# A change to a kernel

A Trainium2 kernel in Tile for eight cores. Each change is traced through the code before it is run; then its result is given, and at the end why.

## The inputs

From the reference program:

~~~python
D_MODEL = 1024
BATCH = 1
SEQ = 1024
DEPTH = 1
HEAD_DIM = 64
N_HEADS_A = 8
N_HEADS_B = 8
N_KV_B = 2
GQA_GROUP = N_HEADS_B // N_KV_B
D_A = N_HEADS_A * HEAD_DIM
D_B = N_HEADS_B * HEAD_DIM
D_KV_B = N_KV_B * HEAD_DIM
D_MIX = D_A + D_B
SPLITS = (D_A, 2 * D_A, 3 * D_A, 4 * D_A, 4 * D_A + D_B, 4 * D_A + D_B + D_KV_B, 4 * D_A + D_B + 2 * D_KV_B)
D_IN = 4 * D_A + 2 * D_B + 2 * D_KV_B
DIL_PATTERNS = ((128, 1), (512, 4), (2048, 16))
BLOCK = 128
GRID_W = 64
ROPE_THETA = 10000.0
N_BUCKETS = 32
MAX_DISTANCE = 1024
PLE_DIM = 256
EPS = 1e-6
NEG_INF = -1e30
kernel_name = "hybrid_dilated_gqa2drope_encoder_layer"
_drawn_inputs = setup_float32
def setup_float32(seed: int = 0) -> dict:
    key = jax.random.key(0)
    ks = jax.random.split(key, 13)
    f32 = jnp.float32
    x = jax.random.normal(ks[0], (BATCH, SEQ, D_MODEL), f32)
    p = jax.random.normal(ks[1], (DEPTH, BATCH, SEQ, PLE_DIM), f32)
    ln_g = 1.0 + 0.02 * jax.random.normal(ks[2], (DEPTH, D_MODEL), f32)
    w_in = jax.random.normal(ks[3], (DEPTH, D_MODEL, D_IN), f32) * D_MODEL ** -0.5
    qn_a = 1.0 + 0.02 * jax.random.normal(ks[4], (DEPTH, HEAD_DIM), f32)
    kn_a = 1.0 + 0.02 * jax.random.normal(ks[5], (DEPTH, HEAD_DIM), f32)
    qn_b = 1.0 + 0.02 * jax.random.normal(ks[6], (DEPTH, HEAD_DIM), f32)
    kn_b = 1.0 + 0.02 * jax.random.normal(ks[7], (DEPTH, HEAD_DIM), f32)
    w_out = jax.random.normal(ks[8], (DEPTH, D_MIX, D_MODEL), f32) * D_MIX ** -0.5
    w_ple = jax.random.normal(ks[9], (DEPTH, PLE_DIM, D_MODEL), f32) * PLE_DIM ** -0.5
    w_pgate = jax.random.normal(ks[10], (DEPTH, D_MODEL, D_MODEL), f32) * D_MODEL ** -0.5
    rel_bias = 0.5 * jax.random.normal(ks[11], (N_BUCKETS, N_HEADS_A), f32)
    return {"x": x, "p": p, "ln_g": ln_g, "w_in": w_in, "qn_a": qn_a, "kn_a": kn_a,
            "qn_b": qn_b, "kn_b": kn_b, "w_out": w_out, "w_ple": w_ple,
            "w_pgate": w_pgate, "rel_bias": rel_bias}
def setup_float32(seed=0):
    import zlib
    import numpy as np
    out = dict(_drawn_inputs(seed))
    spreads = {}
    factors = {'ln_g': 8.0,
     'qn_a': 8.0,
     'kn_a': 8.0,
     'qn_b': 8.0,
     'kn_b': 8.0,
     'rel_bias': 2.916,
     'p': 3.567,
     'w_ple': 3.582,
     'w_pgate': 5.101}
    for name, (base, spread) in spreads.items():
        noise = np.random.default_rng([zlib.crc32(name.encode()), seed]).standard_normal(out[name].shape)
        drawn = base * np.exp(spread * noise) if base else spread * noise
        out[name] = __import__('jax').numpy.asarray(drawn.astype(out[name].dtype))
    for name, factor in factors.items():
        out[name] = (out[name] * factor).astype(out[name].dtype)
    return out
def setup_inputs():
    return {k: jnp.asarray(v).astype(jnp.bfloat16) for k, v in setup_float32(0).items()}
~~~

## The kernel

This version passes the check below.

~~~python
import math
import numpy as np
from concourse import mybir, bass
from concourse.kernels.custom_comms.mesh import tile_mesh_alltoall_device, tile_mesh_allgather_device
F = mybir.ActivationFunctionType
A = mybir.AluOpType
X = mybir.AxisListType
ET = mybir.EngineType
BF = mybir.dt.bfloat16
FH = mybir.dt.float16
F32 = mybir.dt.float32
CORES = ("core_a", "core_b", "hbm")
EPS = 1e-6
MASK = -60000.0
GROUPS = [list(range(8))]
def input_shard_spec():
    return {"rel_bias": (None, CORES)}
def _bucket(rel):
    n = np.abs(rel)
    nf = np.maximum(n, 8).astype(np.float32)
    large = 8 + (np.log(nf / np.float32(8)) / np.float32(math.log(1024 / 8)) * np.float32(8)).astype(np.int32)
    large = np.minimum(large, 15)
    return np.where(rel > 0, 16, 0) + np.where(n < 8, n, large)
def _bias_const():
    o = np.zeros((33, 4, 512), np.float32)
    i = np.arange(512) - 255
    for s in range(4):
        d = i if s < 2 else -i
        if s % 2 == 0:
            c = (np.abs(d) <= 64).astype(int)
        else:
            c = (np.abs(d) <= 64).astype(int) + (d % 4 == 0)
            d = 4 * d
        o[_bucket(d), s, np.arange(512)] = 1.0
        o[32, s] = np.where(c > 0, np.log(np.maximum(c, 1)), MASK)
    return o.reshape(33, 2048).astype(np.float16)
def _rope_const():
    n = 16
    inv = (10000.0 ** (-np.arange(n, dtype=np.float32) / n)).astype(np.float32)
    t = np.arange(1024)
    ang = np.concatenate([(t // 64)[:, None] * inv, (t % 64)[:, None] * inv], -1).astype(np.float32)
    out = np.stack([np.cos(ang), np.sin(ang)], 1)
    return out.reshape(8, 128, 2, 32).transpose(1, 2, 0, 3).reshape(128, 512).astype(np.float16)
def kernel(tc, ins, outs):
    nc = tc.nc
    pid = nc.sync.partition_id()
    pidv = nc.vector.partition_id()
    x = ins["x"][0]
    w = ins["w_in"][0]
    V, S, G, T = nc.vector, nc.scalar, nc.gpsimd, nc.tensor
    eye = np.eye(128, dtype=np.float32)
    ident_c = nc.inline_tensor(np.concatenate([eye, eye[::-1]], 1).astype(np.float16), name="ident_c")
    rope_c = nc.inline_tensor(_rope_const(), name="rope_c")
    bias_c = nc.inline_tensor(_bias_const(), name="bias_c")
    bvec_d = nc.dram_tensor("bvec_d", [4, 512], FH)
    v_d = nc.dram_tensor("v_d", [1024, 65], FH)
    with tc.sbuf_pool(name="cst", bufs=1) as cst, tc.sbuf_pool(name="wk", bufs=2) as wk, \
            tc.psum_pool(name="pA", bufs=3) as pA, tc.psum_pool(name="pS", bufs=2) as pS, \
            tc.manual_schedule(engines={ET.PE, ET.Activation, ET.DVE, ET.SP}):
        def big():
            return pA.tile([128, 1024], F32, name="a")
        idj = cst.tile([128, 256], FH, name="idj")
        ident, anti = idj[:, 0:128], idj[:, 128:256]
        gl = cst.tile([8, 128], BF, name="gl")
        xT = cst.tile([128, 2, 8, 512], BF, name="xT")
        wraw = cst.tile([128, 8, 8, 64], BF, name="wraw")
        wv = w.rearrange("(k p) n -> p k n", p=128)
        pidq = pid // 4
        wsrc = [pid * 64, pid * 64 + 2048, pid * 64 + 512, pidq * 64 + 2560,
                pid * 64 + 1024, pid * 64 + 1536, pidq * 64 + 2688, pid * 64 + 2816]
        def load_w(c):
            ks = slice(4 * c, 4 * c + 4)
            for j, off in enumerate(wsrc):
                nc.sync.dma_start(out=wraw[:, ks, j, :], in_=wv[:, ks, bass.ds(off, 64)])
        def load_x(h, k):
            nc.sync.dma_start_transpose(out=xT[:, h, k, :], in_=x[h * 512:(h + 1) * 512, k * 128:(k + 1) * 128])
        nc.sync.dma_start(out=gl[:], in_=ins["ln_g"][0].rearrange("(k p) -> k p", p=128))
        nc.sync.dma_start(out=idj[:], in_=ident_c[:])
        for c in range(2):
            for k in range(4 * c, 4 * c + 4):
                load_x(0, k)
            load_w(c)
        for k in range(8):
            load_x(1, k)
        rope = cst.tile([128, 2, 8, 32], FH, name="rope")
        G.dma_start(out=rope[:].rearrange("p a b c -> p (a b c)"), in_=rope_c[:])
        gbc = cst.tile([128, 2, 64], BF, name="gbc")
        G.dma_start(out=gbc[:, 0, :], in_=ins["qn_b"][0:1, :].broadcast_to([128, 64]))
        G.dma_start(out=gbc[:, 1, :], in_=ins["kn_b"][0:1, :].broadcast_to([128, 64]))
        ga2 = cst.tile([64, 2], BF, name="ga2")
        G.dma_start(out=ga2[:, 0:1], in_=ins["qn_a"][0:1, :].rearrange("a d -> d a"))
        G.dma_start(out=ga2[:, 1:2], in_=ins["kn_a"][0:1, :].rearrange("a d -> d a"))
        rbb = cst.tile([32, 1], BF, name="rbb")
        G.dma_start(out=rbb[:], in_=ins["rel_bias"][:, :])
        bias_s = cst.tile([33, 2048], FH, name="bias_s")
        G.dma_start(out=bias_s[:], in_=bias_c[:])
        wz = cst.tile([128, 512], BF, name="wz")
        V.memset(wz[:], 0.0)
        warm = big()
        for i in range(10):
            T.matmul(warm[:, 0:512], wz[:, 0:128], wz[:], start=True, stop=True)
        identb = cst.tile([128, 128], BF, name="identb")
        V.tensor_copy(identb[:], ident)
        lg = cst.tile([128, 8], F32, name="lg")
        lgp = pS.tile([128, 8], BF, name="s")
        T.transpose(lgp[:], gl[:], identb[0:8, 0:8])
        V.tensor_copy(lg[:], lgp[:])
        gsc = cst.tile([128, 2, 64], F32, name="gsc")
        G.tensor_scalar(gsc[:, 0, :], gbc[:, 0, :], 0.125, None, A.mult)
        G.tensor_copy(gsc[:, 1, :], gbc[:, 1, :])
        gsw = cst.tile([128, 2, 64], F32, name="gsw")
        gv = gsc[:].rearrange("p a (b c) -> p (a b) c", c=2)
        gw = gsw[:].rearrange("p a (b c) -> p (a b) c", c=2)
        G.tensor_scalar(gw[:, :, 0:1], gv[:, :, 1:2], -1.0, None, A.mult)
        G.tensor_copy(gw[:, :, 1:2], gv[:, :, 0:1])
        RC = cst.tile([128, 8, 2, 64], FH, name="RC")
        RS = cst.tile([128, 8, 2, 64], FH, name="RS")
        for j in range(2):
            for c in range(2):
                for dst, tb, gg in ((RC, 0, gsc), (RS, 1, gsw)):
                    d = dst[:, :, j, :].rearrange("p t (d c) -> p t d c", c=2)[:, :, :, c]
                    g1 = gg[:, j:j + 1, :].rearrange("p o (d c) -> p o d c", c=2)[:, :, :, c]
                    G.tensor_tensor(d, rope[:, tb], g1.broadcast_to([128, 8, 32]), A.mult)
        qA = cst.tile([128, 1024], FH, name="qA")
        kA = cst.tile([128, 1024], FH, name="kA")
        qB = cst.tile([128, 1024], FH, name="qB")
        kB = cst.tile([128, 1024], FH, name="kB")
        vg = cst.tile([128, 8, 2, 130], FH, name="vg")
        for t in (qA, kA):
            G.memset(t[64:128, :], 0.0)
        for t in (qB, kB):
            G.memset(t[0:64, :], 0.0)
        G.memset(kA[64:65, :], 1.0)
        G.memset(kB[0:1, :], 1.0)
        G.memset(vg[:, :, :, 64:65], 1.0)
        wt = cst.tile([128, 8, 512], FH, name="wt")
        sqx = cst.tile([128, 8, 512], BF, name="sqx")
        ones = cst.tile([128, 1], BF, name="ones")
        V.memset(ones[:], 1.0)
        msx = cst.tile([128, 8], F32, name="msx")
        epx = cst.tile([128, 8], F32, name="epx")
        rt = cst.tile([128, 4, 10], F32, name="rt")
        ssq = cst.tile([128, 8, 4], F32, name="ssq")
        qk = cst.tile([128, 8, 4, 64], FH, name="qk")
        pj = [None] * 4
        def proj(t, k):
            for u in range(2):
                i = 2 * t + u
                T.matmul(pj[t][:, u * 512:(u + 1) * 512], xT[:, i // 4, k, (i % 4) * 128:(i % 4) * 128 + 128], wt[:, k, :],
                         start=(k == 0), stop=(k == 7))
        def rowstat(h):
            mp = pS.tile([128, 4], F32, name="s")
            for i in range(4):
                for k in range(8):
                    T.matmul(mp[:, i:i + 1], sqx[:, k, i * 128:(i + 1) * 128], ones[:], start=(k == 0), stop=(k == 7))
            hs = slice(4 * h, 4 * h + 4)
            V.tensor_scalar(msx[:, hs], mp[:], 1.0 / 1024, EPS, A.mult, A.add)
            V.tensor_scalar(epx[:, hs], msx[:, hs], EPS, None, A.mult)
        def s1(t):
            sq = wk.tile([128, 2, 256], F32, name="sq")
            S.activation(sq[:], pj[t][:].rearrange("p (u c) -> p u c", u=2)[:, :, 0:256], F.Square)
            return sq
        def s2(t, sq):
            sl = slice(2 * t, 2 * t + 2)
            V.tensor_reduce(ssq[:, sl, :], sq[:].rearrange("p u (h d) -> p u h d", d=64), X.X, A.add)
            V.scalar_tensor_tensor(rt[:, t, 0:8].rearrange("p (u h) -> p u h", u=2), ssq[:, sl, :], 1.0 / 64,
                                   epx[:, sl].unsqueeze(2).broadcast_to([128, 2, 4]), A.mult, A.add)
            V.tensor_copy(rt[:, t, 8:10], msx[:, sl])
            S.activation(rt[:, t, :], rt[:, t, :], F.Sqrt)
            V.reciprocal(rt[:, t, :], rt[:, t, :])
        def s3(t):
            sl = slice(2 * t, 2 * t + 2)
            V.tensor_tensor(qk[:, sl].rearrange("p u h d -> p u (h d)").rearrange("p u (h d) -> p u h d", d=64),
                            pj[t][:].rearrange("p (u c) -> p u c", u=2)[:, :, 0:256].rearrange("p u (h d) -> p u h d", d=64),
                            rt[:, t, 0:8].rearrange("p (u h) -> p u h", u=2).unsqueeze(3).broadcast_to([128, 2, 4, 64]), A.mult)
            for u in range(2):
                i = 2 * t + u
                S.activation(vg[:, i].rearrange("p b (j d) -> p (b j) d", d=65)[:, :, 0:64],
                             pj[t][:, u * 512 + 256:(u + 1) * 512].rearrange("p (b d) -> p b d", d=64), F.Copy,
                             scale=rt[:, t, 8 + u:9 + u])
            qb = qk[:, sl].rearrange("p u (j b) d -> p u j b d", b=2)[:, :, :, 1, :]
            t1 = wk.tile([128, 2, 2, 64], FH, name="t1")
            t2 = wk.tile([128, 2, 2, 64], FH, name="t2")
            V.tensor_tensor(t1[:], qb, RC[:, sl], A.mult)
            for u in range(2):
                i = 2 * t + u
                qs = qk[:, i].rearrange("p (j b) (d c) -> p j b d c", b=2, c=2)[:, :, 1]
                t2v = t2[:, u].rearrange("p j (d c) -> p j d c", c=2)
                rsv = RS[:, i].rearrange("p j (d c) -> p j d c", c=2)
                for c in range(2):
                    V.tensor_tensor(t2v[:, :, :, c], qs[:, :, :, 1 - c], rsv[:, :, :, c], A.mult)
            V.tensor_tensor(qb, t1[:], t2[:], A.add)
        def s4(t):
            for j, (dA, dB) in enumerate(((qA, qB), (kA, kB))):
                tp = pS.tile([128, 256], FH, name="s")
                for u in range(2):
                    T.transpose(tp[:, u * 128:(u + 1) * 128], qk[:, 2 * t + u, 2 * j:2 * j + 2].rearrange("p b d -> p (b d)"), ident)
                cs = slice(t * 256, (t + 1) * 256)
                if j == 0:
                    V.tensor_scalar(dA[0:64, cs], tp[0:64, :], gA[:], None, A.mult)
                else:
                    V.tensor_copy(dA[0:64, cs], tp[0:64, :])
                S.copy(dB[64:128, cs], tp[64:128, :])
        pj[0] = big()
        pj[1] = big()
        for k in range(8):
            V.tensor_scalar(wt[:, k, :], wraw[:, k].rearrange("p a b -> p (a b)"), lg[:, k:k + 1], None, A.mult)
            S.activation(sqx[:, k, :], xT[:, 0, k, :], F.Square)
            proj(0, k)
            proj(1, k)
        gA = cst.tile([64, 1], F32, name="gA")
        V.scalar_tensor_tensor(gA[:], ga2[:, 0:1], 0.125, ga2[:, 1:2], A.mult, A.mult)
        rb = cst.tile([33, 1], FH, name="rb")
        V.memset(rb[:], 1.0)
        V.tensor_copy(rb[0:32, :], rbb[:])
        rowstat(0)
        sq0 = s1(0)
        sq1 = s1(1)
        pj[2] = big()
        for k in range(8):
            proj(2, k)
        s2(0, sq0)
        s3(0)
        s2(1, sq1)
        for k in range(8):
            S.activation(sqx[:, k, :], xT[:, 1, k, :], F.Square)
        s3(1)
        pj[3] = big()
        for k in range(8):
            proj(3, k)
        rowstat(1)
        s4(0)
        s4(1)
        sq2 = s1(2)
        s2(2, sq2)
        s3(2)
        sq3 = s1(3)
        s2(3, sq3)
        s3(3)
        brow = cst.tile([1, 2048], FH, name="brow")
        for j in range(2):
            bp = big()
            for h in range(2):
                T.matmul(bp[0:1, h * 512:(h + 1) * 512], rb[:], bias_s[:, j * 1024 + h * 512:j * 1024 + (h + 1) * 512], start=True, stop=True)
            S.copy(brow[:, j * 1024:(j + 1) * 1024], bp[0:1, :])
        nc.sync.dma_start(out=bvec_d[:].rearrange("a b -> (a b)").unsqueeze(0), in_=brow[:])
        strips = cst.tile([128, 4, 384], FH, name="strips")
        bsrc = bvec_d[0:1, 0:384]
        nc.sync.dma_start(out=strips[:], in_=bass.AP(bsrc.tensor, bsrc.offset, [[1, 128], [512, 4], [1, 384]]))
        s4(2)
        s4(3)
        nc.sync.dma_start(out=v_d[:].rearrange("(i p) c -> p i c", p=128), in_=vg[:, :, 0, 0:65])
        vcl = cst.tile([128, 2, 4, 65], FH, name="vcl")
        nc.sync.dma_start(out=vcl[:].rearrange("p g r c -> p g (r c)"), in_=v_d[:].rearrange("(g p r) c -> p g (r c)", g=2, r=4))
        wo = cst.tile([128, 8, 1024], BF, name="wo")
        nc.sync.dma_start(out=wo[0:64], in_=ins["w_out"][0, 0:512].rearrange("(k p) n -> p k n", p=64))
        nc.sync.dma_start(out=wo[64:128], in_=ins["w_out"][0, 512:1024].rearrange("(k p) n -> p k n", p=64))
        wp = cst.tile([128, 2, 1024], BF, name="wp")
        nc.sync.dma_start(out=wp[:], in_=ins["w_ple"][0].rearrange("(k p) n -> p k n", p=128))
        pr = cst.tile([128, 256], BF, name="pr")
        for h in range(2):
            nc.sync.dma_start(out=pr[h * 64:(h + 1) * 64, :], in_=ins["p"][0, 0, bass.ds(pid * 64 + h * 512, 64), :])
        wg = cst.tile([128, 8, 1024], BF, name="wg")
        nc.sync.dma_start(out=wg[:], in_=ins["w_pgate"][0].rearrange("(k p) n -> p k n", p=128))
        sg = cst.tile([128, 8, 2, 64], FH, name="sg")
        mA = cst.tile([128, 2, 8], FH, name="mA")
        mB = cst.tile([128, 8], FH, name="mB")
        m23 = cst.tile([1, 1024], F32, name="m23")
        y = cst.tile([128, 8, 2, 64], BF, name="y")
        yT = cst.tile([128, 8, 128], BF, name="yT")
        rden = cst.tile([128, 2, 8], F32, name="rden")
        PA = cst.tile([128, 2, 8, 256], FH, name="PA")
        accs = cst.tile([65, 1024], BF, name="accs")
        def window(i):
            return min(max(128 * i - 64, 0), 768)
        def units(pat, g):
            out = []
            for n in range(4):
                i = 4 * g + n
                if pat == 0:
                    s = window(i)
                    out.append((slice(128 * i, 128 * i + 128), slice(s, s + 256), s - 128 * i + 128))
                else:
                    r, h = i // 2, i % 2
                    out.append((slice(r + 512 * h, r + 512 * h + 509, 4), slice(r, r + 1021, 4), 128 - 128 * h))
            return out
        def band(pat, g, rev, lhs, rhs, kk):
            sp = big()
            us = units(pat, g)
            for b in range(2):
                x0, x1 = us[2 * b][2], us[2 * b + 1][2]
                st = strips[:, 2 * rev + pat, x0:x0 + 256]
                st = bass.AP(st.tensor, st.offset, [list(st.ap[0]), [x1 - x0, 2], [1, 256]])
                T.matmul(sp[:, b * 512:(b + 1) * 512], anti, st, start=True, stop=False, skip_group_check=True)
                for n in (2 * b, 2 * b + 1):
                    T.matmul(sp[:, n * 256:(n + 1) * 256], lhs[0:kk, us[n][0]], rhs[0:kk, us[n][1]], start=False,
                             stop=(n % 2 == 1), skip_group_check=True)
            return sp
        def a_p1(pat, g):
            sp = band(pat, g, 0, qA, kA, 64)
            V.tensor_reduce(mA[:, pat, 4 * g:4 * g + 4], sp[:].rearrange("p (a b) -> p a b", a=4), X.X, A.max)
        def a_p2(pat, g):
            sp = band(pat, g, 1, kA, qA, 128)
            S.activation(PA[:, pat, 4 * g:4 * g + 4, :].rearrange("p a b -> p (a b)"), sp[:], F.Exp)
        def m_row(dst, cols):
            for n in range(cols.shape[1]):
                T.matmul(dst[:, n * 128:(n + 1) * 128], cols[:, n:n + 1], ident, start=True, stop=True)
        def b_p1(i):
            sp = big()
            for h in range(2):
                T.matmul(sp[:, h * 512:(h + 1) * 512], qB[64:128, i * 128:(i + 1) * 128], kB[64:128, h * 512:(h + 1) * 512], start=True, stop=True)
            V.tensor_reduce(mB[:, i:i + 1], sp[:], X.X, A.max)
        def b_row(h):
            mp = pS.tile([1, 512], F32, name="s")
            m_row(mp, mB[:, 4 * h:4 * h + 4])
            S.mul(qB[0:1, h * 512:(h + 1) * 512], mp[:], -1.0)
        def b_p2(h, P, jj):
            sp = big()
            for u in range(2):
                j = 2 * jj + u
                T.matmul(sp[:, u * 512:(u + 1) * 512], kB[:, j * 128:(j + 1) * 128], qB[:, h * 512:(h + 1) * 512], start=True, stop=True)
            S.activation(P[:, 2 * jj:2 * jj + 2, :].rearrange("p a b -> p (a b)"), sp[:], F.Exp)
        def finish(b, h, po):
            r4 = rden[:, b, 4 * h:4 * h + 4]
            V.tensor_scalar(r4, po[:, :, 64:65].rearrange("p a b -> p (a b)"), 2.0, None, A.mult)
            V.reciprocal(r4, r4)
            for n in range(4):
                i = 4 * h + n
                V.scalar_tensor_tensor(y[:, i, b, :], po[:, n, 0:64], rden[:, b, i:i + 1], sg[:, i, b, :], A.mult, A.mult)
        def b_pv(h, P):
            po = pS.tile([128, 4, 65], F32, name="s")
            for n in range(4):
                for j in range(8):
                    T.matmul(po[:, n, :], P[:, j, n * 128:(n + 1) * 128], vg[:, j, 1, 0:65], start=(j == 0), stop=(j == 7))
            finish(1, h, po)
        def a_pv():
            acc = big()
            started = set()
            def mm(c0, c1, step, lhsT, rhs):
                bank = c0 // 512
                T.matmul(acc[0:65, c0:c1:step], lhsT, rhs, start=(bank not in started), stop=True, skip_group_check=True)
                started.add(bank)
            for i in range(8):
                r, g = i // 2, i % 2
                for b in range(2):
                    mm(512 * b + r, 512 * b + r + 509, 4, vcl[:, g, r, :], PA[:, 1, i, b * 128:(b + 1) * 128])
            for j in range(8):
                s = window(j)
                cuts = [s] + [c for c in (512,) if s < c < s + 256] + [s + 256]
                for c0, c1 in zip(cuts, cuts[1:]):
                    mm(c0, c1, 1, vg[:, j, 0, 0:65], PA[:, 0, j, c0 - s:c1 - s])
            V.tensor_copy(accs[:, 0:512], acc[0:65, 0:512])
            S.copy(accs[:, 512:1024], acc[0:65, 512:1024])
        def a_fin(h):
            po = pS.tile([128, 4, 66], BF, name="s")
            for n in range(4):
                i = 4 * h + n
                T.transpose(po[:, n, 0:65], accs[:, i * 128:(i + 1) * 128], identb[0:65, 0:65])
            finish(0, h, po)
        def y_t(h):
            yp = pS.tile([128, 4, 128], BF, name="s")
            for n in range(4):
                T.transpose(yp[:, n, :], y[:, 4 * h + n].rearrange("p a b -> p (a b)"), identb[:])
            V.tensor_copy(yT[:, 4 * h:4 * h + 4, :], yp[:])
        yr = [cst.tile([128, 8, 64], BF, name=f"yr{h}") for h in range(2)]
        og = [cst.tile([64, 8, 1024], BF, name=f"og{h}") for h in range(2)]
        for h in range(2):
            V.tensor_copy(yr[h][:, 0, 0:4], rt[:, 3, 0:4])
            V.tensor_copy(og[h][:, 0, 0:4], rt[0:64, 3, 0:4])
        a_p1(1, 0)
        a_p1(1, 1)
        a_p1(0, 0)
        gview = vg[:, :, :, 65:129].rearrange("p a b c -> p (a b) c")
        sgv = sg[:].rearrange("p a b c -> p (a b) c")
        S.activation(sgv, gview, F.Tanh, scale=0.5)
        a_p1(0, 1)
        mp23 = big()
        m_row(mp23[0:1, :], mA[:, 1, :])
        S.mul(m23[:].rearrange("a (p r) -> a r p", r=4), mp23[0:1, :].rearrange("a (r p) -> a r p", r=4), -1.0)
        b_p1(0)
        mp1 = big()
        m_row(mp1[0:1, :], mA[:, 0, :])
        V.scalar_tensor_tensor(qA[64:65, :], mp1[0:1, :], -1.0, m23[:], A.mult, A.min)
        b_p1(1)
        a_p2(1, 0)
        a_p2(1, 1)
        b_p1(2)
        a_p2(0, 0)
        b_p1(3)
        a_p2(0, 1)
        b_row(0)
        V.scalar_tensor_tensor(sgv, sgv, 1.0, gview, A.add, A.mult)
        PB = [wk.tile([128, 8, 512], FH, name="PB") for _ in range(2)]
        b_p1(4)
        b_p2(0, PB[0], 0)
        a_pv()
        b_p2(0, PB[0], 1)
        b_p1(5)
        a_fin(0)
        b_p2(0, PB[0], 2)
        b_p1(6)
        b_p2(0, PB[0], 3)
        a_fin(1)
        b_p1(7)
        b_pv(0, PB[0])
        y_t(0)
        b_row(1)
        for jj in range(4):
            b_p2(1, PB[1], jj)
        pT = cst.tile([128, 2, 128], BF, name="pT")
        pp = pS.tile([128, 2, 128], BF, name="s")
        for k in range(2):
            T.transpose(pp[:, k, :], pr[:, k * 128:(k + 1) * 128], identb[:])
        V.tensor_copy(pT[:], pp[:])
        ple = cst.tile([128, 8, 128], F32, name="ple")
        pl = big()
        for m in range(8):
            for k in range(2):
                T.matmul(pl[:, m * 128:(m + 1) * 128], wp[:, k, m * 128:(m + 1) * 128], pT[:, k, :], start=(k == 0), stop=(k == 1))
        V.tensor_scalar(ple[:].rearrange("p a b -> p (a b)"), pl[:], 0.5, None, A.mult)
        def a2a(h):
            tile_mesh_alltoall_device(tc, yr[h][:], yT[:, 4 * h:4 * h + 4, :].rearrange("p a b -> p (a b)").rearrange("p (s f) -> p s f", s=8),
                                      replica_groups=GROUPS)
        def x1(h):
            xo = pS.tile([128, 8, 64], F32, name="s")
            for m in range(8):
                for r in range(8):
                    T.matmul(xo[:, m, :], wo[:, r, m * 128:(m + 1) * 128], yr[h][:, r, :], start=(r == 0), stop=(r == 7))
            x1b = wk.tile([128, 8, 64], BF, name="x1b")
            V.tensor_tensor(x1b[:], xo[:], xT[:, h, :, bass.ds(pidv * 64, 64)], A.add)
            return x1b
        def gate(h, x1b):
            gp = pS.tile([128, 8, 64], F32, name="s")
            for m in range(8):
                for k in range(8):
                    T.matmul(gp[:, m, :], wg[:, k, m * 128:(m + 1) * 128], x1b[:, k, :], start=(k == 0), stop=(k == 7))
            th = wk.tile([128, 8, 64], F32, name="th")
            S.activation(th[:], gp[:], F.Tanh, scale=0.5)
            o = wk.tile([128, 8, 64], BF, name="o")
            V.scalar_tensor_tensor(o[:], th[:], 1.0, ple[:, :, h * 64:(h + 1) * 64], A.add, A.mult)
            return o
        def final(h, x1b, o):
            op = big()
            for m in range(8):
                T.matmul(op[0:64, m * 128:(m + 1) * 128], x1b[:, m, :], identb[:], start=True, stop=False)
                T.matmul(op[0:64, m * 128:(m + 1) * 128], o[:, m, :], identb[:], start=False, stop=True)
            ob = wk.tile([64, 1024], BF, name="ob")
            S.copy(ob[:, 0:512], op[0:64, 0:512])
            V.tensor_copy(ob[:, 512:1024], op[0:64, 512:1024])
            tile_mesh_allgather_device(tc, og[h][:], ob[:], "R p f -> S p R f", replica_groups=GROUPS)
            nc.sync.dma_start(out=outs[0][0, h * 512:(h + 1) * 512].rearrange("(r p) f -> p r f", p=64), in_=og[h][:])
        a2a(0)
        xb0 = x1(0)
        b_pv(1, PB[1])
        y_t(1)
        a2a(1)
        o0 = gate(0, xb0)
        final(0, xb0, o0)
        xb1 = x1(1)
        o1 = gate(1, xb1)
        final(1, xb1, o1)
~~~

## The check

Each version is built for the chip and then run in the instruction-level simulator with its race detector on. The run must end, and the outputs must be finite and agree with the reference within bounds. A version can fail by a data race, a semaphore race, a deadlock, NaN or inf, wrong values, a read of memory that it has not written, or a refusal by the build. The simulator fills memory that was never written with NaN and refuses most reads of bytes that still belong to an earlier tile. Tile gives a tile its slot at its first write; tiles of one tag take their slots in the order in which the code first writes them, while other ready work may be reordered; a deadlock over slots is found when the kernel is built.

## Change 1, to the kernel above

~~~diff
--- before.py
+++ after.py
@@ -62,26 +62,26 @@
         idj = cst.tile([128, 256], FH, name="idj")
         ident, anti = idj[:, 0:128], idj[:, 128:256]
         gl = cst.tile([8, 128], BF, name="gl")
-        xT = cst.tile([128, 2, 8, 512], BF, name="xT")
+        xT = cst.tile([128, 8, 1024], BF, name="xT")
         wraw = cst.tile([128, 8, 8, 64], BF, name="wraw")
         wv = w.rearrange("(k p) n -> p k n", p=128)
-        pidq = pid // 4
-        wsrc = [pid * 64, pid * 64 + 2048, pid * 64 + 512, pidq * 64 + 2560,
-                pid * 64 + 1024, pid * 64 + 1536, pidq * 64 + 2688, pid * 64 + 2816]
-        def load_w(c):
+        def load_w(eng, c, me):
+            mq = me // 4
+            offs = [me * 64, me * 64 + 2048, me * 64 + 512, mq * 64 + 2560,
+                    me * 64 + 1024, me * 64 + 1536, mq * 64 + 2688, me * 64 + 2816]
             ks = slice(4 * c, 4 * c + 4)
-            for j, off in enumerate(wsrc):
-                nc.sync.dma_start(out=wraw[:, ks, j, :], in_=wv[:, ks, bass.ds(off, 64)])
-        def load_x(h, k):
-            nc.sync.dma_start_transpose(out=xT[:, h, k, :], in_=x[h * 512:(h + 1) * 512, k * 128:(k + 1) * 128])
-        nc.sync.dma_start(out=gl[:], in_=ins["ln_g"][0].rearrange("(k p) -> k p", p=128))
-        nc.sync.dma_start(out=idj[:], in_=ident_c[:])
-        for c in range(2):
-            for k in range(4 * c, 4 * c + 4):
-                load_x(0, k)
-            load_w(c)
+            for j, off in enumerate(offs):
+                eng.dma_start(out=wraw[:, ks, j, :], in_=wv[:, ks, bass.ds(off, 64)])
+        S.dma_start(out=idj[:], in_=ident_c[:])
+        S.dma_start(out=gl[:], in_=ins["ln_g"][0].rearrange("(k p) -> k p", p=128))
         for k in range(8):
-            load_x(1, k)
+            nc.sync.dma_start_transpose(out=xT[:, k, :], in_=x[:, k * 128:(k + 1) * 128])
+        load_w(S, 0, nc.scalar.partition_id())
+        rbb = cst.tile([32, 1], BF, name="rbb")
+        G.dma_start(out=rbb[:], in_=ins["rel_bias"][:, :])
+        bias_s = cst.tile([33, 2048], FH, name="bias_s")
+        G.dma_start(out=bias_s[:], in_=bias_c[:])
+        load_w(G, 1, nc.gpsimd.partition_id())
         rope = cst.tile([128, 2, 8, 32], FH, name="rope")
         G.dma_start(out=rope[:].rearrange("p a b c -> p (a b c)"), in_=rope_c[:])
         gbc = cst.tile([128, 2, 64], BF, name="gbc")
@@ -90,14 +90,10 @@
         ga2 = cst.tile([64, 2], BF, name="ga2")
         G.dma_start(out=ga2[:, 0:1], in_=ins["qn_a"][0:1, :].rearrange("a d -> d a"))
         G.dma_start(out=ga2[:, 1:2], in_=ins["kn_a"][0:1, :].rearrange("a d -> d a"))
-        rbb = cst.tile([32, 1], BF, name="rbb")
-        G.dma_start(out=rbb[:], in_=ins["rel_bias"][:, :])
-        bias_s = cst.tile([33, 2048], FH, name="bias_s")
-        G.dma_start(out=bias_s[:], in_=bias_c[:])
         wz = cst.tile([128, 512], BF, name="wz")
         V.memset(wz[:], 0.0)
         warm = big()
-        for i in range(10):
+        for i in range(12):
             T.matmul(warm[:, 0:512], wz[:, 0:128], wz[:], start=True, stop=True)
         identb = cst.tile([128, 128], BF, name="identb")
         V.tensor_copy(identb[:], ident)
@@ -127,35 +123,39 @@
         kB = cst.tile([128, 1024], FH, name="kB")
         vg = cst.tile([128, 8, 2, 130], FH, name="vg")
         for t in (qA, kA):
-            G.memset(t[64:128, :], 0.0)
+            V.memset(t[64:128, :], 0.0)
         for t in (qB, kB):
-            G.memset(t[0:64, :], 0.0)
-        G.memset(kA[64:65, :], 1.0)
-        G.memset(kB[0:1, :], 1.0)
-        G.memset(vg[:, :, :, 64:65], 1.0)
-        wt = cst.tile([128, 8, 512], FH, name="wt")
-        sqx = cst.tile([128, 8, 512], BF, name="sqx")
+            V.memset(t[0:64, :], 0.0)
+        V.memset(kA[64:65, :], 1.0)
+        V.memset(kB[0:1, :], 1.0)
+        V.memset(vg[:, :, :, 64:65], 2.0)
         ones = cst.tile([128, 1], BF, name="ones")
         V.memset(ones[:], 1.0)
-        msx = cst.tile([128, 8], F32, name="msx")
-        epx = cst.tile([128, 8], F32, name="epx")
+        rb = cst.tile([33, 1], FH, name="rb")
+        V.memset(rb[:], 1.0)
+        V.tensor_copy(rb[0:32, :], rbb[:])
+        brow = cst.tile([1, 2048], FH, name="brow")
+        for j in range(2):
+            bp = big()
+            for h in range(2):
+                T.matmul(bp[0:1, h * 512:(h + 1) * 512], rb[:], bias_s[:, j * 1024 + h * 512:j * 1024 + (h + 1) * 512], start=True, stop=True)
+            V.tensor_copy(brow[:, j * 1024:(j + 1) * 1024], bp[0:1, :])
+        G.dma_start(out=bvec_d[:].rearrange("a b -> (a b)").unsqueeze(0), in_=brow[:])
+        strips = cst.tile([128, 4, 384], FH, name="strips")
+        bsrc = bvec_d[0:1, 0:384]
+        nc.sync.dma_start(out=strips[:], in_=bass.AP(bsrc.tensor, bsrc.offset, [[1, 128], [512, 4], [1, 384]]))
+        wt = cst.tile([128, 8, 512], FH, name="wt")
+        epx = cst.tile([128, 4, 2], F32, name="epx")
         rt = cst.tile([128, 4, 10], F32, name="rt")
         ssq = cst.tile([128, 8, 4], F32, name="ssq")
         qk = cst.tile([128, 8, 4, 64], FH, name="qk")
+        gA = cst.tile([64, 1], F32, name="gA")
         pj = [None] * 4
         def proj(t, k):
             for u in range(2):
                 i = 2 * t + u
-                T.matmul(pj[t][:, u * 512:(u + 1) * 512], xT[:, i // 4, k, (i % 4) * 128:(i % 4) * 128 + 128], wt[:, k, :],
+                T.matmul(pj[t][:, u * 512:(u + 1) * 512], xT[:, k, i * 128:(i + 1) * 128], wt[:, k, :],
                          start=(k == 0), stop=(k == 7))
-        def rowstat(h):
-            mp = pS.tile([128, 4], F32, name="s")
-            for i in range(4):
-                for k in range(8):
-                    T.matmul(mp[:, i:i + 1], sqx[:, k, i * 128:(i + 1) * 128], ones[:], start=(k == 0), stop=(k == 7))
-            hs = slice(4 * h, 4 * h + 4)
-            V.tensor_scalar(msx[:, hs], mp[:], 1.0 / 1024, EPS, A.mult, A.add)
-            V.tensor_scalar(epx[:, hs], msx[:, hs], EPS, None, A.mult)
         def s1(t):
             sq = wk.tile([128, 2, 256], F32, name="sq")
             S.activation(sq[:], pj[t][:].rearrange("p (u c) -> p u c", u=2)[:, :, 0:256], F.Square)
@@ -164,12 +164,11 @@
             sl = slice(2 * t, 2 * t + 2)
             V.tensor_reduce(ssq[:, sl, :], sq[:].rearrange("p u (h d) -> p u h d", d=64), X.X, A.add)
             V.scalar_tensor_tensor(rt[:, t, 0:8].rearrange("p (u h) -> p u h", u=2), ssq[:, sl, :], 1.0 / 64,
-                                   epx[:, sl].unsqueeze(2).broadcast_to([128, 2, 4]), A.mult, A.add)
-            V.tensor_copy(rt[:, t, 8:10], msx[:, sl])
+                                   epx[:, t, :].unsqueeze(2).broadcast_to([128, 2, 4]), A.mult, A.add)
             S.activation(rt[:, t, :], rt[:, t, :], F.Sqrt)
-            V.reciprocal(rt[:, t, :], rt[:, t, :])
         def s3(t):
             sl = slice(2 * t, 2 * t + 2)
+            V.reciprocal(rt[:, t, :], rt[:, t, :])
             V.tensor_tensor(qk[:, sl].rearrange("p u h d -> p u (h d)").rearrange("p u (h d) -> p u h d", d=64),
                             pj[t][:].rearrange("p (u c) -> p u c", u=2)[:, :, 0:256].rearrange("p u (h d) -> p u h d", d=64),
                             rt[:, t, 0:8].rearrange("p (u h) -> p u h", u=2).unsqueeze(3).broadcast_to([128, 2, 4, 64]), A.mult)
@@ -178,83 +177,72 @@
                 S.activation(vg[:, i].rearrange("p b (j d) -> p (b j) d", d=65)[:, :, 0:64],
                              pj[t][:, u * 512 + 256:(u + 1) * 512].rearrange("p (b d) -> p b d", d=64), F.Copy,
                              scale=rt[:, t, 8 + u:9 + u])
-            qb = qk[:, sl].rearrange("p u (j b) d -> p u j b d", b=2)[:, :, :, 1, :]
-            t1 = wk.tile([128, 2, 2, 64], FH, name="t1")
-            t2 = wk.tile([128, 2, 2, 64], FH, name="t2")
-            V.tensor_tensor(t1[:], qb, RC[:, sl], A.mult)
-            for u in range(2):
-                i = 2 * t + u
-                qs = qk[:, i].rearrange("p (j b) (d c) -> p j b d c", b=2, c=2)[:, :, 1]
-                t2v = t2[:, u].rearrange("p j (d c) -> p j d c", c=2)
-                rsv = RS[:, i].rearrange("p j (d c) -> p j d c", c=2)
-                for c in range(2):
-                    V.tensor_tensor(t2v[:, :, :, c], qs[:, :, :, 1 - c], rsv[:, :, :, c], A.mult)
-            V.tensor_tensor(qb, t1[:], t2[:], A.add)
-        def s4(t):
-            for j, (dA, dB) in enumerate(((qA, qB), (kA, kB))):
-                tp = pS.tile([128, 256], FH, name="s")
+            qb = qk[:, sl].rearrange("p u (j b) d -> p (u j) b d", b=2)[:, :, 1, :]
+            qbc = qb.rearrange("p a (d c) -> p a d c", c=2)
+            t1 = wk.tile([128, 4, 64], FH, name="t1")
+            t2 = wk.tile([128, 4, 64], FH, name="t2")
+            rc = RC[:, sl].rearrange("p u j d -> p (u j) d")
+            rs = RS[:, sl].rearrange("p u j (d c) -> p (u j) d c", c=2)
+            G.tensor_tensor(t1[:], qb, rc, A.mult)
+            for c in range(2):
+                G.tensor_tensor(t2[:].rearrange("p a (d c) -> p a d c", c=2)[:, :, :, c], qbc[:, :, :, 1 - c], rs[:, :, :, c], A.mult)
+            G.tensor_tensor(qb, t1[:], t2[:], A.add)
+        def s4a(t):
+            tp = pS.tile([64, 2, 256], FH, name="s")
+            for j in range(2):
                 for u in range(2):
-                    T.transpose(tp[:, u * 128:(u + 1) * 128], qk[:, 2 * t + u, 2 * j:2 * j + 2].rearrange("p b d -> p (b d)"), ident)
-                cs = slice(t * 256, (t + 1) * 256)
-                if j == 0:
-                    V.tensor_scalar(dA[0:64, cs], tp[0:64, :], gA[:], None, A.mult)
-                else:
-                    V.tensor_copy(dA[0:64, cs], tp[0:64, :])
-                S.copy(dB[64:128, cs], tp[64:128, :])
+                    T.transpose(tp[:, j, u * 128:(u + 1) * 128], qk[:, 2 * t + u, 2 * j, :], ident)
+            cs = slice(t * 256, (t + 1) * 256)
+            V.tensor_scalar(qA[0:64, cs], tp[:, 0, :], gA[:], None, A.mult)
+            S.copy(kA[0:64, cs], tp[:, 1, :])
+        def s4b(t):
+            tp = pS.tile([128, 2, 256], FH, name="s")
+            for j in range(2):
+                for u in range(2):
+                    T.transpose(tp[:, j, u * 128:(u + 1) * 128], qk[:, 2 * t + u, 2 * j:2 * j + 2].rearrange("p b d -> p (b d)"), ident)
+            cs = slice(t * 256, (t + 1) * 256)
+            S.copy(qB[64:128, cs], tp[64:128, 0, :])
+            S.copy(kB[64:128, cs], tp[64:128, 1, :])
         pj[0] = big()
         pj[1] = big()
+        mp = pS.tile([128, 8], F32, name="s")
         for k in range(8):
             V.tensor_scalar(wt[:, k, :], wraw[:, k].rearrange("p a b -> p (a b)"), lg[:, k:k + 1], None, A.mult)
-            S.activation(sqx[:, k, :], xT[:, 0, k, :], F.Square)
+            sqx = wk.tile([128, 1024], BF, name="sqx")
+            S.activation(sqx[:], xT[:, k, :], F.Square)
             proj(0, k)
             proj(1, k)
-        gA = cst.tile([64, 1], F32, name="gA")
+            for i in range(8):
+                T.matmul(mp[:, i:i + 1], sqx[:, i * 128:(i + 1) * 128], ones[:], start=(k == 0 and i == 0), stop=(k == 7), skip_group_check=True)
         V.scalar_tensor_tensor(gA[:], ga2[:, 0:1], 0.125, ga2[:, 1:2], A.mult, A.mult)
-        rb = cst.tile([33, 1], FH, name="rb")
-        V.memset(rb[:], 1.0)
-        V.tensor_copy(rb[0:32, :], rbb[:])
-        rowstat(0)
-        sq0 = s1(0)
-        sq1 = s1(1)
+        V.tensor_scalar(rt[:, :, 8:10], mp[:].rearrange("p (t u) -> p t u", u=2), 1.0 / 1024, EPS, A.mult, A.add)
+        V.tensor_scalar(epx[:], rt[:, :, 8:10], EPS, None, A.mult)
+        sq = [s1(0), s1(1)]
         pj[2] = big()
         for k in range(8):
             proj(2, k)
-        s2(0, sq0)
+        s2(0, sq[0])
+        s2(1, sq[1])
         s3(0)
-        s2(1, sq1)
-        for k in range(8):
-            S.activation(sqx[:, k, :], xT[:, 1, k, :], F.Square)
+        s4a(0)
         s3(1)
         pj[3] = big()
         for k in range(8):
             proj(3, k)
-        rowstat(1)
-        s4(0)
-        s4(1)
-        sq2 = s1(2)
-        s2(2, sq2)
+        sq.append(s1(2))
+        s4a(1)
+        s2(2, sq[2])
         s3(2)
-        sq3 = s1(3)
-        s2(3, sq3)
+        sq.append(s1(3))
+        s2(3, sq[3])
+        s4a(2)
         s3(3)
-        brow = cst.tile([1, 2048], FH, name="brow")
-        for j in range(2):
-            bp = big()
-            for h in range(2):
-                T.matmul(bp[0:1, h * 512:(h + 1) * 512], rb[:], bias_s[:, j * 1024 + h * 512:j * 1024 + (h + 1) * 512], start=True, stop=True)
-            S.copy(brow[:, j * 1024:(j + 1) * 1024], bp[0:1, :])
-        nc.sync.dma_start(out=bvec_d[:].rearrange("a b -> (a b)").unsqueeze(0), in_=brow[:])
-        strips = cst.tile([128, 4, 384], FH, name="strips")
-        bsrc = bvec_d[0:1, 0:384]
-        nc.sync.dma_start(out=strips[:], in_=bass.AP(bsrc.tensor, bsrc.offset, [[1, 128], [512, 4], [1, 384]]))
-        s4(2)
-        s4(3)
+        wo = cst.tile([128, 8, 1024], BF, name="wo")
+        nc.sync.dma_start(out=wo[0:64], in_=ins["w_out"][0, 0:512].rearrange("(k p) n -> p k n", p=64))
+        nc.sync.dma_start(out=wo[64:128], in_=ins["w_out"][0, 512:1024].rearrange("(k p) n -> p k n", p=64))
         nc.sync.dma_start(out=v_d[:].rearrange("(i p) c -> p i c", p=128), in_=vg[:, :, 0, 0:65])
         vcl = cst.tile([128, 2, 4, 65], FH, name="vcl")
         nc.sync.dma_start(out=vcl[:].rearrange("p g r c -> p g (r c)"), in_=v_d[:].rearrange("(g p r) c -> p g (r c)", g=2, r=4))
-        wo = cst.tile([128, 8, 1024], BF, name="wo")
-        nc.sync.dma_start(out=wo[0:64], in_=ins["w_out"][0, 0:512].rearrange("(k p) n -> p k n", p=64))
-        nc.sync.dma_start(out=wo[64:128], in_=ins["w_out"][0, 512:1024].rearrange("(k p) n -> p k n", p=64))
         wp = cst.tile([128, 2, 1024], BF, name="wp")
         nc.sync.dma_start(out=wp[:], in_=ins["w_ple"][0].rearrange("(k p) n -> p k n", p=128))
         pr = cst.tile([128, 256], BF, name="pr")
@@ -265,7 +253,7 @@
         sg = cst.tile([128, 8, 2, 64], FH, name="sg")
         mA = cst.tile([128, 2, 8], FH, name="mA")
         mB = cst.tile([128, 8], FH, name="mB")
-        m23 = cst.tile([1, 1024], F32, name="m23")
+        m1n = cst.tile([1, 1024], F32, name="m1n")
         y = cst.tile([128, 8, 2, 64], BF, name="y")
         yT = cst.tile([128, 8, 128], BF, name="yT")
         rden = cst.tile([128, 2, 8], F32, name="rden")
@@ -322,8 +310,7 @@
             S.activation(P[:, 2 * jj:2 * jj + 2, :].rearrange("p a b -> p (a b)"), sp[:], F.Exp)
         def finish(b, h, po):
             r4 = rden[:, b, 4 * h:4 * h + 4]
-            V.tensor_scalar(r4, po[:, :, 64:65].rearrange("p a b -> p (a b)"), 2.0, None, A.mult)
-            V.reciprocal(r4, r4)
+            V.reciprocal(r4, po[:, :, 64:65].rearrange("p a b -> p (a b)"))
             for n in range(4):
                 i = 4 * h + n
                 V.scalar_tensor_tensor(y[:, i, b, :], po[:, n, 0:64], rden[:, b, i:i + 1], sg[:, i, b, :], A.mult, A.mult)
@@ -367,29 +354,35 @@
         for h in range(2):
             V.tensor_copy(yr[h][:, 0, 0:4], rt[:, 3, 0:4])
             V.tensor_copy(og[h][:, 0, 0:4], rt[0:64, 3, 0:4])
+        a_p1(0, 0)
+        s4a(3)
+        a_p1(0, 1)
+        s4b(0)
         a_p1(1, 0)
-        a_p1(1, 1)
-        a_p1(0, 0)
+        s4b(1)
         gview = vg[:, :, :, 65:129].rearrange("p a b c -> p (a b) c")
         sgv = sg[:].rearrange("p a b c -> p (a b) c")
         S.activation(sgv, gview, F.Tanh, scale=0.5)
-        a_p1(0, 1)
+        G.scalar_tensor_tensor(sgv, sgv, 1.0, gview, A.add, A.mult)
+        a_p1(1, 1)
+        mp1 = big()
+        m_row(mp1[0:1, :], mA[:, 0, :])
+        S.mul(m1n[:], mp1[0:1, :], -1.0)
+        s4b(2)
+        s4b(3)
+        b_p1(0)
         mp23 = big()
         m_row(mp23[0:1, :], mA[:, 1, :])
-        S.mul(m23[:].rearrange("a (p r) -> a r p", r=4), mp23[0:1, :].rearrange("a (r p) -> a r p", r=4), -1.0)
-        b_p1(0)
-        mp1 = big()
-        m_row(mp1[0:1, :], mA[:, 0, :])
-        V.scalar_tensor_tensor(qA[64:65, :], mp1[0:1, :], -1.0, m23[:], A.mult, A.min)
+        V.scalar_tensor_tensor(qA[64:65, :].rearrange("a (p r) -> a r p", r=4), mp23[0:1, :].rearrange("a (r p) -> a r p", r=4), -1.0,
+                               m1n[:].rearrange("a (p r) -> a r p", r=4), A.mult, A.min)
         b_p1(1)
+        a_p2(0, 0)
+        a_p2(0, 1)
+        b_p1(2)
         a_p2(1, 0)
+        b_p1(3)
         a_p2(1, 1)
-        b_p1(2)
-        a_p2(0, 0)
-        b_p1(3)
-        a_p2(0, 1)
         b_row(0)
-        V.scalar_tensor_tensor(sgv, sgv, 1.0, gview, A.add, A.mult)
         PB = [wk.tile([128, 8, 512], FH, name="PB") for _ in range(2)]
         b_p1(4)
         b_p2(0, PB[0], 0)
@@ -427,7 +420,7 @@
                 for r in range(8):
                     T.matmul(xo[:, m, :], wo[:, r, m * 128:(m + 1) * 128], yr[h][:, r, :], start=(r == 0), stop=(r == 7))
             x1b = wk.tile([128, 8, 64], BF, name="x1b")
-            V.tensor_tensor(x1b[:], xo[:], xT[:, h, :, bass.ds(pidv * 64, 64)], A.add)
+            V.tensor_tensor(x1b[:], xo[:], xT[:, :, bass.ds(pidv * 64 + h * 512, 64)], A.add)
             return x1b
         def gate(h, x1b):
             gp = pS.tile([128, 8, 64], F32, name="s")
~~~

### Trace

1. The hunks, in order.
 - `xT` becomes `[128, 8, 1024]`; `load_w(eng, c, me)` runs on ACT (c=0) and Pool (c=1); eight transposes of `[1024,128]` replace sixteen of `[512,128]`; `idj` and `gl` load on ACT.
 - `rbb` and `bias_s` load earlier; there are 12 warm matmuls.
 - Memsets move to DVE and the `vg` column becomes 2.0; `rb`, `brow`, `bvec_d` and `strips` come earlier, with the `bvec_d` write on Pool.
 - `sqx` goes to `wk`; `msx` goes; `epx` is `[128,4,2]`; `rowstat` becomes one `mp`.
 - The reciprocal moves to `s3`; rotation moves to Pool; `s4` splits into `s4a` and `s4b`.
 - `m23` becomes `m1n`; `finish` loses its 2.0; band calls are reordered; the gate product goes to Pool; `x1` indexes the new `xT`.

2. Loads. `wraw[:, ks, j, :]` is written for k 0..3 by ACT DMAs and k 4..7 by Pool DMAs, eight column groups each. The offsets match the removed `wsrc` entry by entry, with `mq = me // 4`. All bytes are written before the `wt` scaling reads them. Each expression is built from the id read on its issuing engine. `pid` is still defined for `pr`. The two new ids are read inside `manual_schedule`; how the builder places that register load is not printed, so a small doubt stays.

3. Transposes. For k=0, `x[:, 0:128]` is `[1024,128]`, two bytes wide, to `xT[:, 0, :]` `[128,1024]`. The Trainium skill's DMA page asks for HWDGE, an SBUF destination, 2-byte data and a partition count that is a multiple of 16; 1024 and 128 satisfy this. All eight are issued from SP, so no second transposing stream exists. Among the readers, `proj` takes `i*128`, with i=7 giving 896..1024; `x1` takes `pidv*64 + h*512`, at most 960..1024. Token order is unchanged.

4. Early bias strip. DVE writes `rb` (1.0 in all 33 rows, then 32 rows from `rbb`), and PE multiplies with `bias_s`. `bp` tiles follow `warm` in tag `a`: warm, bp0, bp1, pj0, pj1, pj2, pj3 over three slots. Does a slot wait loop back? pj0 needs warm's slot; pj1 and pj2 need the bp slots, freed by `V.tensor_copy(brow...)`, which precedes the `wt` loop on DVE. pj3 needs pj0 released by `s3(0)`, which stands before it. No cycle.

5. Is `bvec_d` ordered now that Pool writes and SP reads? It is one tensor with overlapping ranges, and Tile makes the semaphores from access history. The reader's last element is 127+383=510 of a 512 row. SP waits for Pool's DMA, which waits for `brow`, which waits for `bias_s` and `rbb`. None waits for a later SP instruction. Pool may place the `bvec_d` DMA before or after `load_w(G, 1, ...)`; `brow` does not need that load, so either order runs.

6. `mp` sums. It is one bank, 8 columns, with start only for `k == 0 and i == 0`. Would columns 1..7 add to stale data? The PSUM page says a starting matmul clears the whole bank's bits on the quadrants written. M=128 covers all four, so columns 1..7 at k=0 find clear bits and overwrite. At k=1 all eight are set and add; k=7 ends the sum. `proj` lies in other banks, so its starts clear nothing here. `sqx` has two slots; k=2 waits for the k=0 PE reads, which precede it. Closed.

7. Statistics. `rt[:, :, 8:10]` receives mean+EPS as `[128,4,2]`, and `epx` is EPS times that, read before any Sqrt. `s2(t)` fills columns 0:8 and takes the root of all ten. `s3(t)` takes the reciprocal first, before both users. All ten columns are written, and no reader of `msx` remains. `sq` has two slots: `s1(2)` comes after `s2(0)`, `s1(3)` after `s2(1)`.

8. Rotation on Pool. `qb` as `p (u j) b d` has u step 256 and j step 128, so with j of size 2 they merge. `RC` and `RS` merge likewise with steps 128 and 64. `t2[..., c]` takes `qbc[..., 1-c]`, the former formula. Operands are all SBUF, so Pool never touches PSUM. Both `t2` halves are read from `qb` before the final add writes it. Partitions stay in place, so no core reads another core's partitions.

9. `s4a` takes heads 0 and 2, qA and kA, which the rotation leaves alone. `tp` is `[64,2,256]` fp16, 1 KiB, with even contiguous runs. DVE reads `tp[:, 0, :]` and ACT reads `tp[:, 1, :]` in one bank: do they collide? They belong to one tensor, and Tile serializes pairs of engines within a bank. The order DVE then ACT is acyclic. `gA` is written before the first `s4a`. `s4b` transposes both heads and copies partitions 64:128 only; Pool's writes precede its reads.

10. Order against the bands. `a_p1(0, 0)` runs before `s4a(3)`. Does it read unwritten `kA`? For i=3, `window(3)`=320 and keys end at 576; `s4a(2)` has filled 512..768. Queries end at 512. `a_p1(0, 1)` and pattern 1 need all 1024, and come after `s4a(3)`. `b_p1(0)` needs all of `kB` and comes after `s4b(3)`. Rows 64:128 of qA and kA are set by the DVE memsets long before the 128-row `a_p2`.

11. Maximum row. `mp1` is in natural order and copied negated into `m1n`. `mp23` is in (r p) order, with p=128h+p'. Output and `m1n` are viewed `(p r) -> r p`, so element (r,p) is token 4p+r, matching `r + 512*h + 4*p'`. One PSUM tensor input and one SBUF input: legal for DVE. The write precedes the first `a_p2`.

12. Denominator. The 2.0 column gives twice the sum for both branches, through `v_d` for dilated values too, and `finish` inverts it directly: the same factor 0.5 as before. ACT's copies fill 0:64 and 65:129, leaving column 64 intact.

13. Gate on Pool. `sgv = (sgv + 1) * gview` is SBUF only. It waits for the ACT Tanh, which follows the `s4b(1)` copies, which need Pool's rotations 0 and 1. Pool is not listed in `manual_schedule`, but placement goes by readiness, and the Tanh cannot be ready before those rotations. `finish` reads `sg` later. Whether the builder accepts this operation on Pool is not shown by the Trainium skill; no rule refuses it.

14. Space. `sqx` falls from 8 KiB to 4 KiB, `msx` goes, and other sizes stay. PSUM stays 6+2 banks; `mp`, `tp` and the rest fit one bank each.

15. Weighing. No certain fault was found. The riskiest new access is the column-wise accumulation in `mp`, closed by `start=(k == 0 and i == 0)` with its whole-bank clear. Next is the early `a_p1(0, 0)`, closed by `window(3)` ending at 576. The residue is builder acceptance of the Pool product and the new id reads. The forecast is a pass.

Verdict before the run: it passes the check (chance of passing: 80 in 100).

### Result

The version was refused by the build.

~~~text
ValueError: I-547: Engine Pool is invalid for TensorScalarPtr instruction. Must be DVE. A scalar_tensor_tensor runs only on the Vector engine (DVE), and the compiler refuses the program. Use nc.vector.scalar_tensor_tensor
~~~

## Trying a fix

The message says that a `scalar_tensor_tensor` was issued on Pool and that this form runs only on DVE; no tile or size is involved. Change 1 has one such call, `G.scalar_tensor_tensor(sgv, sgv, 1.0, gview, A.add, A.mult)`, where the earlier kernel issued the gate product on `V`. Step 13 left the builder's acceptance open and found no rule against it. The other four `scalar_tensor_tensor` calls, in `s2`, at `gA`, at `qA[64:65, :]` and in `finish`, and the one in `gate`, are all on `V`. A repair needs the same (tanh + 1) * gate from operations that Pool accepts. The kernel that passed already issues `G.tensor_scalar` with an immediate and `G.tensor_tensor` there. Splitting the product into those two keeps it off DVE, as the change intended, whereas moving it to `V` would undo that.

~~~diff
--- before.py
+++ after.py
@@ -364,5 +364,6 @@
         sgv = sg[:].rearrange("p a b c -> p (a b) c")
         S.activation(sgv, gview, F.Tanh, scale=0.5)
-        G.scalar_tensor_tensor(sgv, sgv, 1.0, gview, A.add, A.mult)
+        G.tensor_scalar(sgv, sgv, 1.0, None, A.add)
+        G.tensor_tensor(sgv, sgv, gview, A.mult)
         a_p1(1, 1)
         mp1 = big()
~~~

Both replacements are Pool operations of kinds already accepted, with SBUF operands of shape [128, 16, 64]. The sum is now rounded to fp16 before the product, at most about 2^-11 relative, small beside the later bf16 rounding of `y`. Both work in place on unchanged partitions, and Tile orders the Tanh, the sum, the product and `finish`. No space is added. The remaining risk is a fault that the early refusal hid, such as in the Pool rotation, the `mp` columns or the new id reads. Chance of passing: 82 in 100.

The patched version passed the check.

The run confirms that the builder accepts the split on Pool and that the check finds no second fault behind the refusal; it was not run on a chip. The patch cures the fault for the check. It gives up the single fused instruction and adds one fp16 rounding of the sum, while the gate product stays on Pool as the change intended. One `V.scalar_tensor_tensor` at the same place is the other place to mend.

## Why change 1 failed

The deciding rule comes from the builder's message: this fused operation is legal on one engine alone, wherever its operands lie. That `sgv` and `gview` are both SBUF, which meets the ban on PSUM for Pool, therefore does not help. Before the change the gate product was issued on `V`, and that protected it.

On a chip. The build refuses this version, so no program exists and nothing reaches a chip.

The trace in hindsight. Step 13 went wrong. It reached the deciding line, tested memory placement and readiness, and closed with "no rule refuses it", so the absence of a rule was taken as permission. Step 15 named "builder acceptance of the Pool product" as residue but still forecast a pass.

The printed code gave a hint, though no proof: every earlier `scalar_tensor_tensor` was on `V`, while Pool carried only `tensor_scalar`, `tensor_tensor`, `tensor_copy`, `memset` and DMAs. The edit thus paired an engine with an operation in a way that nothing in the kernel had exercised, unlike the rotation of step 8, whose `G.tensor_tensor` form the `RC`/`RS` loop already used.

Step 8, on the rotation that was also moved to Pool, holds. Step 10 has a harmless slip: `a_p1(0, 1)` does not need all 1024 tokens, since its queries are 512 to 1023 and its keys 448 to 1023; its place after `s4a(3)` is still required.

To carry over. When a change moves an instruction to another engine, check that the engine accepts that very operation as well as its operands' memory; `scalar_tensor_tensor` belongs on DVE only, while Pool takes the split into `tensor_scalar` and `tensor_tensor` for an add and a mult on SBUF operands, as here.
